# A change to a kernel

A Trainium2 kernel in Tile. Each change is traced through the code before it is run; then its result is given, and at the end why.

## The inputs

From the reference program:

~~~python
D_MODEL = 1024
BATCH = 1
SEQ = 512
DEPTH = 1
GRID_W = 64
CTX_LEN = 256
EPS = 1e-6
N_MOD = 6
HG_HEADS = 8
HG_DK = 128
HG_DV = 128
HG_WIDTH = HG_HEADS * HG_DK
HG_CHUNK = 32
CONV_WIDTH = D_MODEL
CONV_K = 3
N_HEADS = 16
N_KV_HEADS = 4
HEAD_DIM = 64
GQA_GROUP = N_HEADS // N_KV_HEADS
ATTN_WIDTH = N_HEADS * HEAD_DIM
KV_WIDTH = N_KV_HEADS * HEAD_DIM
Q_BLOCK = 128
ROPE_THETA = 10000.0
ATTN_SCALE = HEAD_DIM ** -0.5
N_BRANCHES = 3
IN_SPLITS = (HG_WIDTH,) * 5 + (CONV_WIDTH,) * 3 + (ATTN_WIDTH, KV_WIDTH, KV_WIDTH) + (D_MODEL,) * N_BRANCHES
IN_WIDTH = 5 * HG_WIDTH + 3 * CONV_WIDTH + ATTN_WIDTH + 2 * KV_WIDTH + N_BRANCHES * D_MODEL
N_EXPERTS = 16
EXPERT_FF = 1024
CAPACITY_FACTOR = 2
kernel_name = 'hybrid_diffusion_hgrn2_conv_gqa_ecmoe'
_drawn_inputs = setup_inputs
def setup_inputs(seed: int = 0) -> dict:
    key = jax.random.key(seed)
    ks = jax.random.split(key, 23)
    def nrm(k, shape, scale):
        return jax.random.normal(k, shape, jnp.float32) * scale
    return {
        'x': nrm(ks[0], (BATCH, SEQ, D_MODEL), 1.0),
        'c': nrm(ks[1], (BATCH, D_MODEL), 1.0),
        'ctx': nrm(ks[2], (BATCH, CTX_LEN, D_MODEL), 1.0),
        'c_ctx': nrm(ks[3], (D_MODEL,), 1.0),
        'ada_w': nrm(ks[4], (DEPTH, D_MODEL, N_MOD * D_MODEL), 0.5 * D_MODEL ** -0.5),
        'ada_b': nrm(ks[5], (DEPTH, N_MOD * D_MODEL), 0.02),
        'norm1_g': 1.0 + nrm(ks[6], (DEPTH, D_MODEL), 0.1),
        'norm2_g': 1.0 + nrm(ks[7], (DEPTH, D_MODEL), 0.1),
        'w_in': nrm(ks[8], (DEPTH, D_MODEL, IN_WIDTH), D_MODEL ** -0.5),
        'hg_lb_logits': nrm(ks[9], (DEPTH, 2, HG_WIDTH), 1.0),
        'hg_norm_g': 1.0 + nrm(ks[10], (DEPTH, HG_WIDTH), 0.1),
        'conv_w': nrm(ks[11], (DEPTH, CONV_K, CONV_WIDTH), CONV_K ** -0.5),
        'q_norm_g': 1.0 + nrm(ks[12], (DEPTH, HEAD_DIM), 0.1),
        'k_norm_g': 1.0 + nrm(ks[13], (DEPTH, HEAD_DIM), 0.1),
        'w_proj_a': nrm(ks[14], (DEPTH, HG_WIDTH, D_MODEL), HG_WIDTH ** -0.5),
        'w_proj_b': nrm(ks[15], (DEPTH, CONV_WIDTH, D_MODEL), CONV_WIDTH ** -0.5),
        'w_proj_c': nrm(ks[16], (DEPTH, ATTN_WIDTH, D_MODEL), ATTN_WIDTH ** -0.5),
        'w_out': nrm(ks[17], (DEPTH, D_MODEL, D_MODEL), D_MODEL ** -0.5),
        'router_w': nrm(ks[18], (DEPTH, D_MODEL, N_EXPERTS), D_MODEL ** -0.5),
        'w_gate': nrm(ks[19], (DEPTH, N_EXPERTS, D_MODEL, EXPERT_FF), D_MODEL ** -0.5),
        'w_up': nrm(ks[20], (DEPTH, N_EXPERTS, D_MODEL, EXPERT_FF), D_MODEL ** -0.5),
        'w_down': nrm(ks[21], (DEPTH, N_EXPERTS, EXPERT_FF, D_MODEL), EXPERT_FF ** -0.5),
        'final_norm_g': 1.0 + nrm(ks[22], (D_MODEL,), 0.1),
    }
def setup_inputs(seed=0):
    import zlib
    import numpy as np
    out = dict(_drawn_inputs(seed))
    spreads = {}
    factors = {'ctx': 7.296,
     'c_ctx': 3.165,
     'norm2_g': 3.078,
     'hg_norm_g': 4.908,
     'q_norm_g': 8.0,
     'k_norm_g': 8.0}
    for name, (base, spread) in spreads.items():
        noise = np.random.default_rng([zlib.crc32(name.encode()), seed]).standard_normal(out[name].shape)
        drawn = base * np.exp(spread * noise) if base else spread * noise
        out[name] = jnp.asarray(drawn.astype(out[name].dtype))
    for name, factor in factors.items():
        out[name] = (out[name] * factor).astype(out[name].dtype)
    return out
~~~

## The kernel

This version passes the check below. Parts that the changes do not touch are left out, as marked.

~~~python
from contextlib import ExitStack
import numpy as np
import concourse.bass as bass
import concourse.tile as tile
from concourse import mybir
F32 = mybir.dt.float32
F32R = mybir.dt.float32r
U8 = mybir.dt.uint8
AF = mybir.ActivationFunctionType
OP = mybir.AluOpType
AX = mybir.AxisListType
PSUM = bass.MemoryType.PSUM
D = 1024
S = 512
CT = 256
NT = CT + S
KC = D // 128
HEADS = 8
EPS = 1e-6
W_Q, W_ZF, W_ZB, W_I, W_G, W_P5, W_P6, W_P7 = (i * 1024 for i in range(8))
W_AQ = 8192
W_AK = 9216
W_AV = 9472
W_GATE = 9728
NE = 16
CAP = 64
RING = 17
RA = 7
RB = 15
class Stop(Exception):
    pass
def body(tc, x, ctx, cvec, ada_w, ada_b, n1g, n2g, hgn, convw, qg, kg, fng, w_in, w_pa, w_pb, w_pc, w_out,
         router, w_gate, w_up, w_down, ident_d, masks_d, cos_d, sin_d, iota_d, out, dbg=None, stop=None, es=None):
    nc = tc.nc
    act, dve, pool, pe, sp = nc.scalar, nc.vector, nc.gpsimd, nc.tensor, nc.sync
    dbg = dbg or {}
    def opn(name, side="left", space=None, bufs=1, **kw):
        e = ExitStack()
        if space is None:
            p = e.enter_context(tc.tile_pool(name=name, bufs=bufs, side=side, **kw))
        else:
            p = e.enter_context(tc.tile_pool(name=name, bufs=bufs, space=space, **kw))
        es.push(lambda *a, e=e: e.close())
        return p, e
    def dump(name, src):
        if name in dbg:
            sp.dma_start(dbg[name], src)
    const, const_e = opn("const")
    ident = const.tile([128, 128], F32, name="ident")
    identr = const.tile([128, 128], F32R, name="identr")
    eps = const.tile([128, 1], F32, name="eps")
    ones = const.tile([128, 128], F32, name="ones")
    gac = const.tile([128, KC], F32, name="gac")
    gfc = const.tile([128, KC], F32, name="gfc")
    masks = const.tile([128, 8, 128], U8, name="masks")
    iota = const.tile([128, 64], F32, name="iota")
    vecs = const.tile([128, 8, 8], F32, name="vecs")
    ab = const.tile([128, 2, 2, 8], F32, name="ab")
    ab2 = const.tile([128, 2, 8], F32, name="ab2")
    modT = const.tile([128, 4, 4, 2], F32, name="modT")
    rt = const.tile([128, KC, NE], F32, name="rt")
    ps, ps_e = opn("ps", space=PSUM, bufs=2)
    def split(hi, lo, src):
        act.activation(hi, src, AF.Copy)
        dve.tensor_sub(lo, src, hi)
    sp.dma_start(ident, ident_d)
    act.dma_start(vecs[:, 0], n1g)
    act.dma_start(vecs[:, 1], n2g)
# ... lines 69 to 71 left out
    dve.memset(ones, 1.0)
    dve.tensor_copy(identr, ident)
    ws, ws_e = opn("ws", bufs=2)
    oTp, oT_e = opn("oTp")
    oK = oTp.tile([128, 4, D], F32, name="oK")
    sso = oTp.tile([128, HEADS, 4], F32, name="sso")
    hlp, hl_e = opn("hlp")
    hH = hlp.tile([128, KC, S], F32R, name="hH")
    hL = hlp.tile([128, KC, S], F32R, name="hL")
    hcp, hc_e = opn("hcp")
    cH = hcp.tile([128, KC, CT], F32R, name="cH")
    cL = hcp.tile([128, KC, CT], F32R, name="cL")
    st, st_e = opn("st", side="right")
    cs = st.tile([128, KC, 2], F32, name="cs")
    sp.dma_start(cs, cvec)
    sc = const.tile([128, KC, 32], F32, name="sc")
    dve.memset(sc, 0.0)
    sg0 = st.tile([128, KC, 2], F32, name="sg0")
    act.activation(sg0, cs, AF.Sigmoid)
    dve.tensor_mul(sc[:, :, 0:2], cs, sg0)
    xin = st.tile([128, 6, D], F32, name="xin")
# ... lines 93 to 96 left out
    def ada_start(g, tmp, psum, tag):
        adab = tmp.tile([128, 512], F32, name="adab")
        dve.memset(adab, 0.0)
        for j in range(4):
            for r in range(2):
                act.dma_start(adab[32 * j + r:32 * j + r + 1], ada_b[:, g, j])
        return g, adab, psum.tile([128, 512], F32, name=tag)
    def ada_step(job, k, w):
        g, adab, p = job
        sp.dma_start(w, ada_w[k * 128:(k + 1) * 128, g * 2048:(g + 1) * 2048])
        for j in range(4):
            pe.matmul(p[32 * j:32 * j + 32], sc[:, k], w[:, j * 512:(j + 1) * 512],
                      start=k == 0, stop=k == KC - 1)
    def ada_end(job, tmp):
        g, adab, p = job
        m = tmp.tile([128, 512], F32, name=f"mod{g}")
        dve.tensor_add(m, p, adab)
        pt = ps.tile([128, 4, 128], F32, name="d")
        for c in range(4):
            pe.transpose(pt[:, c], m[:, c * 128:(c + 1) * 128], ident)
        dve.tensor_copy(modT, pt.rearrange("p c (j r) -> p c j r", r=32)[:, :, :, 0:2])
        return m
    def wraw():
        return ws.tile([128, 2048], F32, name="raw", bufs=3)
    ss = st.tile([128, 6], F32, name="ss")
    xnT = st.tile([128, KC, NT], F32, name="xnT")
    for t in range(6):
        junk = st.tile([128, D], F32, name="junk")
        act.activation(junk, xin[:, t], AF.Square, accum_out=ss[:, t:t + 1])
    act.activation(ss, ss, AF.Sqrt, scale=1.0 / D, bias=eps)
    dve.reciprocal(ss, ss)
    for t in range(6):
        dve.tensor_scalar(xin[:, t], xin[:, t], ss[:, t:t + 1], None, op0=OP.mult)
    pst, pst_e = opn("pst", space=PSUM, bufs=4)
    for k in range(KC):
        for t0, n in ((0, 2), (2, 4)):
            pt = pst.tile([128, 4, 128], F32, name="pt")
            for t in range(n):
                pe.transpose(pt[:, t], xin[:, t0 + t, k * 128:(k + 1) * 128], ident)
            dve.tensor_copy(xnT[:, k, t0 * 128:(t0 + n) * 128], pt[:, 0:n].rearrange("p t c -> p (t c)"))
    pst_e.close()
    mkf = st.tile([128, 8, 128], F32, name="mkf")
    turn = [0]
    def adaw():
        turn[0] ^= 1
        return st.tile([128, 2048], F32, name="adaw", bufs=2) if turn[0] else wraw()
    job = ada_start(0, st, ps, "d")
    for k in range(KC):
        ada_step(job, k, adaw())
    ada_end(job, st)
    for r in range(2):
# ... lines 148 to 150 left out
        a_v = ab[:, r, 0].rearrange("p (j c) -> p j c", j=2)
        dve.scalar_tensor_tensor(a_v, sc_v, 1.0, g_v, op0=OP.add, op1=OP.mult)
        dve.tensor_copy(ab[:, r, 1].rearrange("p (j c) -> p j c", j=2), sh_v)
    for k in range(KC):
        for hi, lo, o, n, r in ((cH, cL, 0, CT, 1), (hH, hL, CT, S, 0)):
            hf = st.tile([128, S], F32, name="hf", bufs=2)
            dve.tensor_scalar(hf[:, :n], xnT[:, k, o:o + n], ab[:, r, 0, k:k + 1], ab[:, r, 1, k:k + 1],
                              op0=OP.mult, op1=OP.add)
            split(hi[:, k], lo[:, k], hf[:, :n])
    first = [None]
    def small_loads():
        sp.dma_start(mkf, masks_d)
        sp.dma_start(iota, iota_d)
        sp.dma_start(rt, router)
        pool.tensor_copy(masks, mkf)
    last_w = [None]
    def wblock(src, c0):
        raw = ws.tile([128, KC, 256], F32, name="raw", bufs=3)
        last_w[0] = sp.dma_start(raw, src[:, c0:c0 + 256].rearrange("(k p) n -> p k n", p=128))
        wh = ws.tile([128, KC, 256], F32R, name="wh")
        wl = ws.tile([128, KC, 256], F32R, name="wl")
        split(wh, wl, raw)
        return wh, wl
    def mm3(p, lh, ll, rh, rl):
        for k in range(KC):
            pe.matmul(p, lh(k), rh(k), start=k == 0, stop=False)
            pe.matmul(p, lh(k), rl(k), start=False, stop=False)
            pe.matmul(p, ll(k), rh(k), start=False, stop=k == KC - 1)
    def cols(w, i):
        return (lambda k: w[0][:, k, i * 128:(i + 1) * 128]), (lambda k: w[1][:, k, i * 128:(i + 1) * 128])
    def lat_T(w, i, act_h=None, act_l=None):
        p = ps.tile([128, 512], F32, name="d")
        a, b = act_h if act_h is not None else hH, act_l if act_l is not None else hL
        mm3(p, *cols(w, i), lambda k: a[:, k], lambda k: b[:, k])
        return p
    def ctx_T(w, i):
        p = ps.tile([128, 512], F32, name="d")
        mm3(p[:, :CT], *cols(w, i), lambda k: cH[:, k], lambda k: cL[:, k])
        return p
    def tok(w, t, p):
        h, l, o = (cH, cL, t * 128) if t < 2 else (hH, hL, (t - 2) * 128)
        mm3(p, lambda k: h[:, k, o:o + 128], lambda k: l[:, k, o:o + 128],
            lambda k: w[0][:, k], lambda k: w[1][:, k])
    first[0] = wblock(w_in, W_I)
    small_loads()
    st_e.close()
    if stop == "A":
        dump("hH", hH.bitcast(F32)); dump("hL", hL.bitcast(F32)); dump("cH", cH.bitcast(F32))
        raise Stop
    bp, b_e = opn("bp", side="right", reuse_waits="tile")
    bT = bp.tile([128, KC, S], F32, name="bT")
    hg, hg_e = opn("hg", side="right", reuse_waits="tile")
    pc, pc_e = opn("pc", space=PSUM, bufs=3)
    def hgrn_head(h, v, tt, kk, qq, qs):
        A = hg.tile([128, 4, 128], F32, name="A", bufs=2)
        ksum = hg.tile([128, S + 2], F32, name="kc", bufs=2)[:, 0:S]
        pool.tensor_add(ksum, kk[:, 0, CT:], kk[:, 1, CT:])
        p = pc.tile([128, 4, 128], F32, name="lv")
        for c in range(4):
            s = slice(c * 128, (c + 1) * 128)
            pe.matmul(p[:, c], ksum[:, s], qs[:, s], start=True, stop=True)
        act.activation(A, p, AF.Copy)
        W = S
        qo = qq.offset
        for lv in range(7):
            m = 1 << lv
            def pairs(ap):
                return ap.rearrange("p (n two m) -> p n two m", two=2, m=m)
            kc = hg.tile([128, S + 2], F32, name="kc", bufs=2)[:, 0:S]
            act.activation(pairs(kc),
                           bass.AP(tensor=kk.tensor, offset=kk.offset + CT,
                                   ap=[list(kk.ap[0]), [2 * m, S // (2 * m)], [NT + m, 2], [1, m]]), AF.Copy)
            p = pc.tile([128, 4, 128], F32, name="lv")
            for c in range(4):
                q_mix = bass.AP(tensor=qq.tensor, offset=qo + c * 128,
                                ap=[list(qq.ap[0]), [2 * m, 64 // m], [W + m, 2], [1, m]])
                pe.matmul(p[:, c], kc[:, c * 128:(c + 1) * 128], q_mix, start=True, stop=True)
            dve.copy_predicated(A, masks[:, lv:lv + 1].to_broadcast([128, 4, 128]), p)
            tf, tb = pairs(tt[:, 0]), pairs(tt[:, 1])
            n2 = NT // (2 * m)
            nq = S // (2 * m)
            nx = CT // (2 * m)
            kf, kb = pairs(kk[:, 0]), pairs(kk[:, 1])
            qb, qf = pairs(qq[:, 0]), pairs(qq[:, 1])
            dve.tensor_mul(qf[:, :, 1], qf[:, :, 1], tf[:, nx:, 0, 0:1].to_broadcast([128, nq, m]))
            dve.tensor_mul(qb[:, :, 0], qb[:, :, 0], tb[:, nx:, 1, 0:1].to_broadcast([128, nq, m]))
            dve.tensor_mul(kf[:, :, 0], kf[:, :, 0], tf[:, :, 1, 0:1].to_broadcast([128, n2, m]))
            pool.tensor_mul(kb[:, :, 1], kb[:, :, 1], tb[:, :, 0, 0:1].to_broadcast([128, n2, m]))
            ta = tt.rearrange("p d (n two m) -> p (d n) two m", two=2, m=m)
            dve.tensor_mul(ta[:, :, 0, 0:1], ta[:, :, 0, 0:1], ta[:, :, 1, 0:1])
        order = [(0, 0), (0, 1), (0, 2), (0, 3), (0, 4), (1, 1), (1, 0), (1, 5), (1, 4), (1, 3)]
        state = {}
        cur = {0: None, 1: None}
        for i0 in (0, 5):
            for j0, n in ((0, 4), (4, 1)):
                seg = order[i0 + j0:i0 + j0 + n]
                pk = pc.tile([128, 4, 128], F32, name="mi")
                for i, (d, c) in enumerate(seg):
                    pe.transpose(pk[:, i], kk[:, d, c * 128:(c + 1) * 128], ident)
                kt = hg.tile([128, 4, 128], F32, name="kt", bufs=1)
                act.activation(kt[:, :n], pk[:, :n], AF.Copy)
                pv = pc.tile([128, 4, 128], F32, name="mi")
                for i, (d, c) in enumerate(seg):
                    pe.matmul(pv[:, i], kt[:, i], v[:, c], start=True, stop=True)
                for i, (d, c) in enumerate(seg):
                    sn = hg.tile([128, 128], F32, name=f"S{d}", bufs=5)
# ... lines 257 to 264 left out
        po = pc.tile([128, 4, 128], F32, name="mi")
# ... lines 266 to 271 left out
        for c in range(4):
            jk = hg.tile([128, 128], F32, name="jk")
            act.activation(jk, po[:, c], AF.Square, accum_out=sso[:, h, c:c + 1])
    for r in range(4):
        w = first[0] or wblock(w_in, W_I + r * 256)
        first[0] = None
        vs = [hg.tile([128, 6, 128], F32, name="v", bufs=3) for _ in range(2)]
        if r:
            for t in range(0, 6, 2):
                p = ps.tile([128, 2, 256], F32, name="d")
                tok(w, t, p[:, 0])
                tok(w, t + 1, p[:, 1])
                for i in range(2):
                    act.activation(vs[i][:, t:t + 2], p[:, :, i * 128:i * 128 + 128], AF.Copy)
        else:
            pt = [pc.tile([128, 512], F32, name="mi") for _ in range(3)] + \
                 [pc.tile([128, 512], F32, name="lv") for _ in range(3)]
            for k in range(KC):
                for t in range(6):
                    h_, l_, o = (cH, cL, t * 128) if t < 2 else (hH, hL, (t - 2) * 128)
                    hs, ls = h_[:, k, o:o + 128], l_[:, k, o:o + 128]
                    q = pt[t][:, :256]
                    pe.matmul(q, hs, w[0][:, k], start=k == 0, stop=False)
                    pe.matmul(q, hs, w[1][:, k], start=False, stop=False)
                    pe.matmul(q, ls, w[0][:, k], start=False, stop=k == KC - 1)
            for t in range(6):
                for i in range(2):
                    act.activation(vs[i][:, t], pt[t][:, i * 128:i * 128 + 128], AF.Copy)
        hd = []
        for i in range(2):
            tt = hg.tile([128, 2, NT], F32, name="tt", bufs=3)
            kk = hg.tile([128, 2, NT], F32, name="kk", bufs=3)
            qq = hg.tile([128, 2, S], F32, name="qq", bufs=3)
            hd.append((tt, kk, qq))
        for d, c0 in ((0, W_ZF), (1, W_ZB)):
            w = wblock(w_in, c0 + r * 256)
            for i in range(2):
                tt, kk, qq = hd[i]
                p = lat_T(w, i)
                act.activation(tt[:, d, CT:], p, AF.Sigmoid)
                act.activation(kk[:, d, CT:], p, AF.Sigmoid, scale=-1.0)
                p = ctx_T(w, i)
                act.activation(tt[:, d, :CT], p[:, :CT], AF.Sigmoid)
                act.activation(kk[:, d, :CT], p[:, :CT], AF.Sigmoid, scale=-1.0)
        w = wblock(w_in, W_Q + r * 256)
        for i in range(2):
            tt, kk, qq = hd[i]
            p = lat_T(w, i)
            qs = hg.tile([128, S], F32, name="qs", bufs=1)
            act.activation(qs, p, AF.Copy)
            dve.tensor_mul(qq[:, 1], qs, tt[:, 0, CT:])
            dve.tensor_mul(qq[:, 0], qs, tt[:, 1, CT:])
            hgrn_head(2 * r + i, vs[i], tt, kk, qq, qs)
    act.activation(sso, sso, AF.Sqrt, scale=1.0 / 128, bias=eps)
    dve.reciprocal(sso, sso)
    def conv(i, tmp, tag):
        w6 = wblock(w_in, W_P6 + i * 256)
        for c in range(2):
            p = lat_T(w6, c)
            act.activation(bT[:, 2 * i + c], p, AF.Copy)
        w7 = wblock(w_in, W_P7 + i * 256)
        for c in range(2):
            k = 2 * i + c
            p = lat_T(w7, c)
            u = tmp.tile([128, S + 2], F32, name=tag, bufs=2)
            pool.memset(u[:, 0:1], 0.0)
            pool.memset(u[:, S + 1:S + 2], 0.0)
            dve.tensor_mul(u[:, 1:S + 1], p, bT[:, k])
            dve.tensor_scalar(bT[:, k], u[:, 0:S], vecs[:, 3, k:k + 1], None, op0=OP.mult)
            for j in (1, 2):
                dve.scalar_tensor_tensor(bT[:, k], u[:, j:j + S], vecs[:, 3 + j, k:k + 1], bT[:, k],
                                         op0=OP.mult, op1=OP.add)
        w5 = wblock(w_in, W_P5 + i * 256)
        for c in range(2):
            p = lat_T(w5, c)
            dve.tensor_mul(bT[:, 2 * i + c], p, bT[:, 2 * i + c])
    conv(0, hg, "kc")
    conv(1, hg, "kc")
# ... lines 350 to 355 left out
    cT = cb.tile([128, KC, S], F32, name="cT")
    kv, kv_e = opn("kv", side="right", reuse_waits="tile")
    kn = kv.tile([128, 6, 4, 64], F32, name="kn")
    va = kv.tile([128, 6, 256], F32, name="va")
    ropeq = kv.tile([128, 4, 4, 32], F32, name="ropeq")
    ropek = kv.tile([128, 4, 4, 32], F32, name="ropek")
    gk = kv.tile([128, 64], F32, name="gk")
    kt_, kt_e = opn("ktmp", side="right", reuse_waits="tile")
    cst = kt_.tile([128, 2, 4, 32], F32, name="cst")
    gq = kt_.tile([128, 64], F32, name="gq")
    act.dma_start(cst[:, 0], cos_d)
    act.dma_start(cst[:, 1], sin_d)
    act.dma_start(gq, bass.AP(tensor=qg.tensor, offset=qg.offset, ap=[[0, 128], [1, 64]]))
    act.dma_start(gk, bass.AP(tensor=kg.tensor, offset=kg.offset, ap=[[0, 128], [1, 64]]))
    dve.tensor_scalar(gq, gq, 0.125, None, op0=OP.mult)
    for tab, g in ((ropeq, gq), (ropek, gk)):
        for i, (cs_i, par) in enumerate(((0, 0), (1, 1), (1, 0), (0, 1))):
            dve.tensor_mul(tab[:, i], cst[:, cs_i], g[:, None, par::2].to_broadcast([128, 4, 32]))
    w = wblock(w_in, W_AK)
    kf = kt_.tile([128, 6, 4, 64], F32, name="kf")
    ssk = kt_.tile([128, 6, 4], F32, name="ssk")
    for t in range(0, 6, 2):
        p = ps.tile([128, 2, 256], F32, name="d")
        tok(w, t, p[:, 0])
        tok(w, t + 1, p[:, 1])
        act.activation(kf[:, t:t + 2].rearrange("p t h d -> p t (h d)"), p, AF.Copy)
        sq = kt_.tile([128, 2, 4, 64], F32, name="sq", bufs=2)
        act.activation(sq.rearrange("p t h d -> p t (h d)"), p, AF.Square)
        dve.tensor_reduce(ssk[:, t:t + 2], sq, axis=AX.X, op=OP.add)
    act.activation(ssk, ssk, AF.Sqrt, scale=1.0 / 64, bias=eps)
    dve.reciprocal(ssk, ssk)
    def rope(out_v, in_v, tab, nt, tmp, nh=4):
        shape = [128, nt, nh, 32]
        x1, x2 = in_v[:, :, :, 0::2], in_v[:, :, :, 1::2]
        tb = [tab[:, i][:, :, None, :].to_broadcast(shape) for i in range(4)]
        ta = [tmp.tile(shape, F32, name=f"rope{i}") for i in range(4)]
        dve.tensor_mul(ta[0], x1, tb[0])
        pool.tensor_mul(ta[1], x2, tb[1])
        dve.tensor_sub(out_v[:, :, :, 0:32], ta[0], ta[1])
        dve.tensor_mul(ta[2], x1, tb[2])
        pool.tensor_mul(ta[3], x2, tb[3])
        dve.tensor_add(out_v[:, :, :, 32:64], ta[2], ta[3])
    dve.tensor_mul(kf, kf, ssk[:, :, :, None].to_broadcast([128, 6, 4, 64]))
    for par in range(2):
        dve.tensor_mul(kn[:, 0:2, :, par * 32:par * 32 + 32], kf[:, 0:2, :, par::2],
                       gk[:, None, None, par::2].to_broadcast([128, 2, 4, 32]))
    rope(kn[:, 2:6], kf[:, 2:6], ropek, 4, kt_)
    w = wblock(w_in, W_AV)
    for t in range(0, 6, 2):
        p = ps.tile([128, 2, 256], F32, name="d")
        tok(w, t, p[:, 0])
        tok(w, t + 1, p[:, 1])
        act.activation(va[:, t:t + 2], p, AF.Copy)
    kt_e.close()
    hc_e.close()
    at, at_e = opn("at", side="right", reuse_waits="tile")
    psc, psc_e = opn("psc", space=PSUM, bufs=2)
    for g in range(4):
        kst = at.tile([128, 2, NT], F32R, name="kst")
        for t0 in (0, 3):
            ksp = at.tile([128, 3, 2, 128], F32R, name="spl", bufs=2)
            src = kn[:, t0:t0 + 3, g, :]
            for r in range(2):
                act.activation(ksp[:, :, 0, r * 64:r * 64 + 64], src, AF.Copy)
                dve.tensor_sub(ksp[:, :, 1, r * 64:r * 64 + 64], src, ksp[:, :, 0, 0:64])
            for hl in range(2):
                p = psc.tile([128, 4, 128], F32R, name="tp")
                for t in range(3):
                    pe.transpose(p[:, t], ksp[:, t, hl], identr)
                act.activation(kst[:, hl, t0 * 128:(t0 + 3) * 128],
                               p[:, 0:3].rearrange("p t c -> p (t c)").bitcast(F32), AF.Copy)
        w = wblock(w_in, W_AQ + g * 256)
        qst = at.tile([128, 4, S], F32R, name="qst")
        for half in range(2):
            p = ps.tile([128, 2, 256], F32, name="d")
            tok(w, 2 + 2 * half, p[:, 0])
            tok(w, 3 + 2 * half, p[:, 1])
            qf = at.tile([128, 2, 4, 64], F32, name="qf")
            act.activation(qf.rearrange("p t h d -> p t (h d)"), p, AF.Copy)
            sq = at.tile([128, 2, 4, 64], F32, name="qsq")
            act.activation(sq.rearrange("p t h d -> p t (h d)"), p, AF.Square)
            ssq = at.tile([128, 2, 4], F32, name="ssq", bufs=2)
            dve.tensor_reduce(ssq, sq, axis=AX.X, op=OP.add)
            act.activation(ssq, ssq, AF.Sqrt, scale=1.0 / 64, bias=eps)
            dve.reciprocal(ssq, ssq)
            dve.tensor_mul(qf, qf, ssq[:, :, :, None].to_broadcast([128, 2, 4, 64]))
            qo = at.tile([128, 2, 4, 64], F32, name="qsq")
            rope(qo, qf, ropeq[:, :, 2 * half:2 * half + 2], 2, at)
            qsp = at.tile([128, 2, 4, 128], F32R, name="spl", bufs=2)
            split(qsp[:, :, :, 0:64], qsp[:, :, :, 64:128], qo)
            for hp in range(2):
                p = psc.tile([128, 4, 128], F32R, name="tp")
                for h2 in range(2):
                    for t in range(2):
                        pe.transpose(p[:, 2 * h2 + t], qsp[:, t, 2 * hp + h2], identr)
                act.activation(qst[:, 2 * hp:2 * hp + 2, half * 256:half * 256 + 256],
                               p.rearrange("p (h t) c -> p h (t c)", t=2).bitcast(F32), AF.Copy)
        for hp in range(2):
            den = at.tile([128, 4, 2], F32, name="den", bufs=2)
            for qt in range(4):
                pts = []
                for hh in range(2):
                    h = 2 * hp + hh
                    p = psc.tile([128, 2, 512], F32, name="sc")
                    ql = qst[:, h, qt * 128:qt * 128 + 128]
                    for b, n in ((0, 512), (1, 256)):
                        pe.matmul(p[:, b, :n], ql, kst[:, 0, b * 512:b * 512 + n], start=True, stop=False)
                        pe.matmul(p[:, b, :n], ql, kst[:, 1, b * 512:b * 512 + n], start=False, stop=True)
                    pf = p.rearrange("p a b -> p (a b)")[:, :NT]
                    mx = at.tile([128, 1], F32, name="mx", bufs=4)
                    dve.tensor_reduce(mx, pf, axis=AX.X, op=OP.max, negate=True)
                    e = at.tile([128, NT], F32, name="e", bufs=2)
                    act.activation(e, pf, AF.Exp, bias=mx, accum_out=den[:, qt, hh:hh + 1])
                    pt = at.tile([128, 6, 128], F32, name="pt", bufs=4)
                    for t0, n in ((0, 4), (4, 2)):
                        tp = psc.tile([128, 4, 128], F32, name="tp")
                        for t in range(n):
                            pe.transpose(tp[:, t], e[:, (t0 + t) * 128:(t0 + t + 1) * 128], ident)
                        if t0:
                            dve.tensor_copy(pt[:, t0:t0 + n], tp[:, :n])
                        else:
                            act.activation(pt[:, t0:t0 + n], tp[:, :n], AF.Copy)
                    pts.append(pt)
                av = psc.tile([128, 128], F32, name="tp")
                for t in range(6):
                    for hh in range(2):
                        pe.matmul(av[hh * 64:hh * 64 + 64], va[:, t, g * 64:g * 64 + 64], pts[hh][:, t],
                                  start=t == 0, stop=t == 5)
                dve.tensor_copy(cT[:, 2 * g + hp, qt * 128:qt * 128 + 128], av)
            dve.reciprocal(den, den)
            tp = psc.tile([128, 4, 128], F32, name="tp")
            for qt in range(4):
                rx = at.tile([128, 2, 64], F32, name="rx", bufs=2)
                dve.tensor_copy(rx, den[:, qt, :, None].to_broadcast([128, 2, 64]))
                pe.transpose(tp[:, qt], rx.rearrange("p a b -> p (a b)"), ident)
            dve.tensor_mul(cT[:, 2 * g + hp], cT[:, 2 * g + hp], tp.rearrange("p a b -> p (a b)"))
        if g in (1, 2):
            conv(g + 1, at, "u")
# ... lines 494 to 496 left out
    if stop == "C":
        dump("cT", cT)
        dump("bT", bT)
        raise Stop
# ... lines 501 to 504 left out
    def column(src, put):
        p = pl.tile([128, KC], F32, name="tp")
        for k in range(KC):
            pe.matmul(p[:, k:k + 1], src[:, k * 128:(k + 1) * 128], ones[:, 0:1], start=True, stop=True)
        put(p)
    def ada_more():
        if not todo:
            return
        g, k = todo.pop(0)
        w = wraw()
        sp.dma_start(w, ada_w[k * 128:(k + 1) * 128, g * 2048:(g + 1) * 2048])
        if k == 0:
            accs[g] = acp.tile([128, 2048], F32, name="acc")
            ab_r = acp.tile([1, 2048], F32, name="abr")
            act.dma_start(ab_r, ada_b[:, g].rearrange("o j n -> o (j n)"))
            dve.tensor_scalar(accs[g], w, sc[:, k, 0:1], None, op0=OP.mult)
            dve.tensor_add(accs[g][0:1], accs[g][0:1], ab_r)
        else:
            dve.scalar_tensor_tensor(accs[g], w, sc[:, k, 0:1], accs[g], op0=OP.mult, op1=OP.add)
        if k == KC - 1:
            lo, hi = accs[g][:, 0:1024], accs[g][:, 1024:2048]
            if g == 1:
                column(lo, lambda p: dve.tensor_copy(gac, p))
                column(hi, lambda p: dve.tensor_copy(ab2[:, 1], p))
            else:
                column(lo, lambda p: dve.scalar_tensor_tensor(ab2[:, 0], p, 1.0, vecs[:, 1], op0=OP.add,
                                                              op1=OP.mult))
                column(hi, lambda p: dve.tensor_copy(gfc, p))
    yp, y_e = opn("yp", reuse_waits="tile")
    y = yp.tile([128, KC, S], F32, name="y")
    brp, br_e = opn("brp", reuse_waits="tile", bufs=KC)
    sgp, sg_e = opn("sgp", reuse_waits="tile", bufs=2)
    def br_tiles(get):
        hs, ls = [], []
        for k in range(KC):
            h = brp.tile([128, S], F32R, name="brh")
            l = brp.tile([128, S], F32R, name="brl")
            split(h, l, get(k))
            hs.append(h)
            ls.append(l)
        return hs, ls
    def branch(b, w_p, get):
        hs = ls = None
        for j2 in range(4):
# ... lines 549 to 552 left out
            for i in range(2):
                p = lat_T(wg, i)
                sg = sgp.tile([128, S], F32, name="sg")
# ... lines 556 to 560 left out
            for i in range(2):
                j = 2 * j2 + i
                p = ps.tile([128, 512], F32, name="d")
# ... lines 564 to 575 left out
    x1 = xp.tile([128, 4, D], F32, name="x1")
    fn = xp.tile([128, D], F32, name="fn")
    act.dma_start(fn, bass.AP(tensor=fng.tensor, offset=fng.offset, ap=[[0, 128], [1, D]]))
    gsp, gs_e = opn("gsp", side="right", reuse_waits="tile")
    gs = gsp.tile([128, HEADS, S], F32, name="gs")
    for j2 in range(4):
        w = wblock(w_in, W_G + j2 * 256)
        for i in range(2):
            h = 2 * j2 + i
            p = lat_T(w, i)
            sg = sgp.tile([128, S], F32, name="sg")
            act.activation(sg, p, AF.Sigmoid)
            dve.tensor_mul(gs[:, h], sg, p)
    def a_lat(h):
        v = oK[:, :, h * 128:(h + 1) * 128]
        dve.tensor_mul(v, v, sso[:, h, :, None].to_broadcast([128, 4, 128]))
        p = pl.tile([128, 4, 128], F32, name="tp")
        for c in range(4):
            pe.transpose(p[:, c], v[:, c], ident)
        dve.scalar_tensor_tensor(gs[:, h], p.rearrange("p a b -> p (a b)"), vecs[:, 2, h:h + 1], gs[:, h],
                                 op0=OP.mult, op1=OP.mult)
        return gs[:, h]
# ... lines 598 to 600 left out
    gb_f = xp.tile([128, D], F32, name="gb_f")
    wo, wo_e = opn("wo", side="right", reuse_waits="tile")
    gb_a = wo.tile([128, D], F32, name="gb_a")
    for col, dst in ((gac, gb_a), (gfc, gb_f)):
        for h in range(2):
            p = ps.tile([128, 4, 128], F32, name="d")
            for c in range(4):
                dg = wo.tile([128, 128], F32, name="dg", bufs=2)
# ... lines 609 to 617 left out
    ssp = wo.tile([128, 4, 4], F32, name="ssp")
    ss2 = xp.tile([128, 4], F32, name="ss2")
    aff = xp.tile([128, 4, NE], F32, name="aff")
    ra = wo.tile([128, KC, NE], F32, name="ra")
    dve.tensor_mul(ra, rt, ab2[:, 0, :, None].to_broadcast([128, KC, NE]))
    rb = wo.tile([128, NE], F32, name="rb")
    pb = ps.tile([128, 512], F32, name="d")
# ... lines 625 to 628 left out
    lg = [pr_.tile([128, NE], F32, name=f"lg{t}") for t in range(4)]
    pend = []
    def partial_logits(j2, t):
        tp = pr_.tile([128, 2, 2, 128], F32, name="tp", bufs=2)
        for kk in range(2):
            for i in range(2):
                pe.transpose(tp[:, kk, i], x1[:, t + i, j2 * 256 + kk * 128:j2 * 256 + kk * 128 + 128], ident)
        xT = wo.tile([128, 2, 2, 128], F32, name="xT", bufs=3)
        act.activation(xT, tp, AF.Copy)
        for i in range(2):
            for kk in range(2):
                k = 2 * j2 + kk
                pe.matmul(lg[t + i], xT[:, kk, i], ra[:, k], start=k == 0, stop=k == KC - 1)
    for j2 in range(4):
        w = wblock(w_out, j2 * 256)
        cs_ = slice(j2 * 256, j2 * 256 + 256)
        xr = wo.tile([128, 4, 256], F32, name="xr", bufs=2)
        act.dma_start(xr, x[:, cs_].rearrange("(t p) n -> p t n", p=128))
        for t in range(0, 4, 2):
            p = ps.tile([128, 2, 256], F32, name="d")
# ... lines 649 to 652 left out
            xt = wo.tile([128, 2, 256], F32, name="xt", bufs=2)
# ... lines 654 to 658 left out
            for i in range(2):
                jk = wo.tile([128, 256], F32, name="jk", bufs=2)
                act.activation(jk, x1[:, t + i, cs_], AF.Square, accum_out=ssp[:, t + i, j2:j2 + 1])
    partial_logits(*pend.pop())
    dve.tensor_reduce(ss2, ssp, axis=AX.X, op=OP.add)
# ... lines 664 to 687 left out
    def more(n):
        for mat, e, kk in wsrc[len(loaded):len(loaded) + n]:
            t = rings[len(loaded) % RING].tile([128, 2, D], F32, name="mw")
            sp.dma_start(t, mat[e, kk * 256:kk * 256 + 256].rearrange("(a p) f -> p a f", p=128))
            loaded.append(t)
# ... lines 693 to 695 left out
    wsel = sm.tile([128, NE // 2], F32, name="wsel")
    slot = sm.tile([128, 4, NE], F32, name="slot")
    rp, rp_e = opn("rp", side="right", reuse_waits="tile")
    mx = rp.tile([128, 4], F32, name="rmx")
    dve.tensor_reduce(mx, aff, axis=AX.X, op=OP.max)
    dve.tensor_sub(aff, aff, mx[:, :, None].to_broadcast([128, 4, NE]))
    act.activation(aff, aff, AF.Exp)
    dve.tensor_reduce(mx, aff, axis=AX.X, op=OP.add)
    dve.reciprocal(mx, mx)
    dve.tensor_mul(aff, aff, mx[:, :, None].to_broadcast([128, 4, NE]))
    pa = ps.tile([128, S], F32, name="d")
    for t in range(4):
        pe.transpose(pa[:NE, t * 128:(t + 1) * 128], aff[:, t], ident)
    wk = rp.tile([NE, S], F32, name="wk")
    dve.tensor_copy(wk, pa[:NE])
    for r in range(CAP // 8):
        m8 = rp.tile([NE, 8], F32, name="m8", bufs=2)
        dve.max(m8, wk)
        dve.match_replace(wk, m8, wk, -1.0)
    msk = rp.tile([NE, S], F32, name="msk")
    dve.tensor_scalar(msk, wk, 0.0, None, op0=OP.is_lt)
    one16 = rp.tile([NE, S], F32, name="one16")
    pool.memset(one16, 1.0)
    pos = rp.tile([NE, S], F32, name="pos")
    dve.tensor_tensor_scan(pos, one16, msk, 0.0, OP.mult, OP.add)
    dve.tensor_mul(pos, pos, msk)
    pp_ = ps.tile([128, 4, NE], F32, name="d")
# ... lines 723 to 734 left out
    acc = mo.tile([128, 4, D], F32, name="moe")
    def gather(pr):
        e0 = 2 * pr
        oh = mo.tile([128, 4, 2, CAP], F32R, name="oh", bufs=2)
# ... lines 739 to 741 left out
        ohs = mo.tile([128, 4, 2 * CAP], F32, name="ohs", bufs=2)
        dve.tensor_mul(ohs, ohf, ss2[:, :, None].to_broadcast([128, 4, 2 * CAP]))
        xT = mo.tile([128, KC, 2 * CAP], F32, name="xT", bufs=2)
        for k4 in range(2):
            p = ps.tile([128, 4, 128], F32, name="d")
# ... lines 747 to 752 left out
        pw = ps.tile([128, NE], F32, name="d")
# ... lines 754 to 761 left out
    def nxt():
        t = loaded[used[0]]
        used[0] += 1
        return t
    for pr in range(NE // 2):
        xT, oh = xs[pr]
        pg = pm.tile([128, 2, 512], F32, name="pg")
        pu = pm.tile([128, 2, 512], F32, name="pu")
        py = pm.tile([128, 2, 512], F32, name="py")
# ... lines 771 to 782 left out
        hid = mo.tile([128, D], F32, name="hid")
        act.activation(hid, pg.rearrange("p a b -> p (a b)"), AF.Silu)
        dve.tensor_mul(hid, hid, pu.rearrange("p a b -> p (a b)"))
        hT = mo.tile([128, KC, 128], F32, name="hT")
        for h4 in range(2):
            tp = ps.tile([128, 4, 128], F32, name="d")
# ... lines 789 to 801 left out
        oT_t = mo.tile([128, S], F32R, name="ohT")
        tp = ps.tile([128, 4, 128], F32R, name="d")
# ... lines 804 to 806 left out
        yt = mo.tile([128, D], F32, name="hid")
        yH = mo.tile([128, D], F32R, name="yH")
        yL = mo.tile([128, D], F32R, name="yL")
# ... lines 810 to 816 left out
        for t in range(4):
            for hf_ in range(2):
                sl = slice(hf_ * 512, hf_ * 512 + 512)
                p = ps.tile([128, 512], F32, name="d")
# ... lines 821 to 827 left out
    for t in range(4):
        jk = mo.tile([128, D], F32, name="hid")
        sf = mo.tile([128, 1], F32, name="sf", bufs=4)
# ... lines 831 to 835 left out
def layout(inp):
    f = {k: np.ascontiguousarray(np.asarray(v)) for k, v in inp.items()}
    def pp(v):
        return v.reshape(8, 128).T
# ... lines 840 to 872 left out
    a["iota_d"] = np.tile(np.arange(1, 65, dtype=np.float32), (128, 1))
    return {k: np.ascontiguousarray(v) for k, v in a.items()}
_ORDER = ["x", "ctx", "cvec", "ada_w", "ada_b", "n1g", "n2g", "hgn", "convw", "qg", "kg", "fng", "w_in", "w_pa",
          "w_pb", "w_pc", "w_out", "router", "w_gate", "w_up", "w_down", "ident_d", "masks_d", "cos_d", "sin_d",
          "iota_d"]
def kernel(**inputs):
# ... lines 879 to 883 left out
    for n in _ORDER:
        arrays[f"in_{n}_dram"] = lay[n]
        args[n] = nc.dram_tensor(f"in_{n}_dram", lay[n].shape, mybir.dt.from_np(lay[n].dtype),
                                 kind="ExternalInput").ap()
    args["out"] = nc.dram_tensor("out_0_dram", (1, S, D), F32, kind="ExternalOutput").ap()
# ... lines 889 to 894 left out
~~~

## The check

Each version is built for the chip and then run in the instruction-level simulator with its race detector on. The run must end, and the outputs must be finite and agree with the reference within bounds. A version can fail by a data race, a semaphore race, a deadlock, NaN or inf, wrong values, a read of memory that it has not written, or a refusal by the build. The simulator fills memory that was never written with NaN and refuses most reads of bytes that still belong to an earlier tile. Tile gives a tile its slot at its first write; tiles of one tag take their slots in the order in which the code first writes them, while other ready work may be reordered; a deadlock over slots is found when the kernel is built.

## Change 1, to the kernel above

~~~diff
--- before.py
+++ after.py
@@ -27,6 +27,7 @@
 RING = 17
 RA = 7
 RB = 15
+MANUAL = {mybir.EngineType.PE}
 class Stop(Exception):
     pass
 def body(tc, x, ctx, cvec, ada_w, ada_b, n1g, n2g, hgn, convw, qg, kg, fng, w_in, w_pa, w_pb, w_pc, w_out,
@@ -171,11 +172,15 @@
         wl = ws.tile([128, KC, 256], F32R, name="wl")
         split(wh, wl, raw)
         return wh, wl
-    def mm3(p, lh, ll, rh, rl):
+    def mm3_steps(p, lh, ll, rh, rl):
         for k in range(KC):
             pe.matmul(p, lh(k), rh(k), start=k == 0, stop=False)
             pe.matmul(p, lh(k), rl(k), start=False, stop=False)
             pe.matmul(p, ll(k), rh(k), start=False, stop=k == KC - 1)
+            yield
+    def mm3(*a):
+        for _ in mm3_steps(*a):
+            pass
     def cols(w, i):
         return (lambda k: w[0][:, k, i * 128:(i + 1) * 128]), (lambda k: w[1][:, k, i * 128:(i + 1) * 128])
     def lat_T(w, i, act_h=None, act_l=None):
@@ -183,13 +188,21 @@
         a, b = act_h if act_h is not None else hH, act_l if act_l is not None else hL
         mm3(p, *cols(w, i), lambda k: a[:, k], lambda k: b[:, k])
         return p
+    def lat_T_steps(w, i):
+        p = ps.tile([128, 512], F32, name="d")
+        for _ in mm3_steps(p, *cols(w, i), lambda k: hH[:, k], lambda k: hL[:, k]):
+            yield 2
+        return p
     def ctx_T(w, i):
         p = ps.tile([128, 512], F32, name="d")
         mm3(p[:, :CT], *cols(w, i), lambda k: cH[:, k], lambda k: cL[:, k])
         return p
     def tok(w, t, p):
+        for _ in tok_steps(w, t, p):
+            pass
+    def tok_steps(w, t, p):
         h, l, o = (cH, cL, t * 128) if t < 2 else (hH, hL, (t - 2) * 128)
-        mm3(p, lambda k: h[:, k, o:o + 128], lambda k: l[:, k, o:o + 128],
+        return mm3_steps(p, lambda k: h[:, k, o:o + 128], lambda k: l[:, k, o:o + 128],
             lambda k: w[0][:, k], lambda k: w[1][:, k])
     first[0] = wblock(w_in, W_I)
     small_loads()
@@ -324,16 +337,15 @@
             hgrn_head(2 * r + i, vs[i], tt, kk, qq, qs)
     act.activation(sso, sso, AF.Sqrt, scale=1.0 / 128, bias=eps)
     dve.reciprocal(sso, sso)
-    def conv(i, tmp, tag):
-        w6 = wblock(w_in, W_P6 + i * 256)
+    def conv6(i, w):
         for c in range(2):
-            p = lat_T(w6, c)
+            p = yield from lat_T_steps(w, c)
             act.activation(bT[:, 2 * i + c], p, AF.Copy)
-        w7 = wblock(w_in, W_P7 + i * 256)
+    def conv7(i, w, tmp, tag, bufs):
         for c in range(2):
             k = 2 * i + c
-            p = lat_T(w7, c)
-            u = tmp.tile([128, S + 2], F32, name=tag, bufs=2)
+            p = yield from lat_T_steps(w, c)
+            u = tmp.tile([128, S + 2], F32, name=tag, bufs=bufs)
             pool.memset(u[:, 0:1], 0.0)
             pool.memset(u[:, S + 1:S + 2], 0.0)
             dve.tensor_mul(u[:, 1:S + 1], p, bT[:, k])
@@ -341,12 +353,31 @@
             for j in (1, 2):
                 dve.scalar_tensor_tensor(bT[:, k], u[:, j:j + S], vecs[:, 3 + j, k:k + 1], bT[:, k],
                                          op0=OP.mult, op1=OP.add)
-        w5 = wblock(w_in, W_P5 + i * 256)
+    def conv5(i, w):
         for c in range(2):
-            p = lat_T(w5, c)
+            p = yield from lat_T_steps(w, c)
             dve.tensor_mul(bT[:, 2 * i + c], p, bT[:, 2 * i + c])
-    conv(0, hg, "kc")
-    conv(1, hg, "kc")
+    def conv_items(i, tmp, tag, bufs):
+        return [(W_P6 + i * 256, lambda w: conv6(i, w)), (W_P7 + i * 256, lambda w: conv7(i, w, tmp, tag, bufs)),
+                (W_P5 + i * 256, lambda w: conv5(i, w))]
+    class Filler:
+        def __init__(self, items):
+            self.items, self.cur, self.credit = list(items), None, 0.0
+            self.w = wblock(w_in, self.items[0][0])
+        def fill(self, amount):
+            self.credit += amount
+            while self.credit > 0 and (self.cur or self.items):
+                if self.cur is None:
+                    w, fn = self.w, self.items.pop(0)[1]
+                    self.cur = fn(w)
+                    self.w = wblock(w_in, self.items[0][0]) if self.items else None
+                try:
+                    self.credit -= next(self.cur)
+                except StopIteration:
+                    self.cur = None
+        def drain(self):
+            self.fill(1e9)
+    Filler(conv_items(0, hg, "kc", 2) + conv_items(1, hg, "kc", 2)).drain()
     hg_e.close()
     pc_e.close()
     if stop == "B":
@@ -358,11 +389,11 @@
     kn = kv.tile([128, 6, 4, 64], F32, name="kn")
     va = kv.tile([128, 6, 256], F32, name="va")
     ropeq = kv.tile([128, 4, 4, 32], F32, name="ropeq")
-    ropek = kv.tile([128, 4, 4, 32], F32, name="ropek")
-    gk = kv.tile([128, 64], F32, name="gk")
     kt_, kt_e = opn("ktmp", side="right", reuse_waits="tile")
     cst = kt_.tile([128, 2, 4, 32], F32, name="cst")
     gq = kt_.tile([128, 64], F32, name="gq")
+    gk = kt_.tile([128, 64], F32, name="gk")
+    ropek = kt_.tile([128, 4, 4, 32], F32, name="ropek")
     act.dma_start(cst[:, 0], cos_d)
     act.dma_start(cst[:, 1], sin_d)
     act.dma_start(gq, bass.AP(tensor=qg.tensor, offset=qg.offset, ap=[[0, 128], [1, 64]]))
@@ -410,8 +441,9 @@
     hc_e.close()
     at, at_e = opn("at", side="right", reuse_waits="tile")
     psc, psc_e = opn("psc", space=PSUM, bufs=2)
-    for g in range(4):
-        kst = at.tile([128, 2, NT], F32R, name="kst")
+    ksts, qsts, dens = {}, {}, {}
+    def keys(g):
+        kst = at.tile([128, 2, NT], F32R, name="kst", bufs=2)
         for t0 in (0, 3):
             ksp = at.tile([128, 3, 2, 128], F32R, name="spl", bufs=2)
             src = kn[:, t0:t0 + 3, g, :]
@@ -424,12 +456,16 @@
                     pe.transpose(p[:, t], ksp[:, t, hl], identr)
                 act.activation(kst[:, hl, t0 * 128:(t0 + 3) * 128],
                                p[:, 0:3].rearrange("p t c -> p (t c)").bitcast(F32), AF.Copy)
-        w = wblock(w_in, W_AQ + g * 256)
-        qst = at.tile([128, 4, S], F32R, name="qst")
+                yield 0.4
+        ksts[g] = kst
+    def queries(g, w):
+        yield from keys(g)
+        qst = at.tile([128, 4, S], F32R, name="qst", bufs=2)
         for half in range(2):
             p = ps.tile([128, 2, 256], F32, name="d")
-            tok(w, 2 + 2 * half, p[:, 0])
-            tok(w, 3 + 2 * half, p[:, 1])
+            for i in range(2):
+                for _ in tok_steps(w, 2 + 2 * half + i, p[:, i]):
+                    yield 1
             qf = at.tile([128, 2, 4, 64], F32, name="qf")
             act.activation(qf.rearrange("p t h d -> p t (h d)"), p, AF.Copy)
             sq = at.tile([128, 2, 4, 64], F32, name="qsq")
@@ -443,6 +479,10 @@
             rope(qo, qf, ropeq[:, :, 2 * half:2 * half + 2], 2, at)
             qsp = at.tile([128, 2, 4, 128], F32R, name="spl", bufs=2)
             split(qsp[:, :, :, 0:64], qsp[:, :, :, 64:128], qo)
+            pend = qsp
+            if half == 0:
+                first_half = qsp
+        for half, qsp in ((0, first_half), (1, pend)):
             for hp in range(2):
                 p = psc.tile([128, 4, 128], F32R, name="tp")
                 for h2 in range(2):
@@ -450,47 +490,74 @@
                         pe.transpose(p[:, 2 * h2 + t], qsp[:, t, 2 * hp + h2], identr)
                 act.activation(qst[:, 2 * hp:2 * hp + 2, half * 256:half * 256 + 256],
                                p.rearrange("p (h t) c -> p h (t c)", t=2).bitcast(F32), AF.Copy)
-        for hp in range(2):
-            den = at.tile([128, 4, 2], F32, name="den", bufs=2)
-            for qt in range(4):
-                pts = []
-                for hh in range(2):
-                    h = 2 * hp + hh
-                    p = psc.tile([128, 2, 512], F32, name="sc")
-                    ql = qst[:, h, qt * 128:qt * 128 + 128]
-                    for b, n in ((0, 512), (1, 256)):
-                        pe.matmul(p[:, b, :n], ql, kst[:, 0, b * 512:b * 512 + n], start=True, stop=False)
-                        pe.matmul(p[:, b, :n], ql, kst[:, 1, b * 512:b * 512 + n], start=False, stop=True)
-                    pf = p.rearrange("p a b -> p (a b)")[:, :NT]
-                    mx = at.tile([128, 1], F32, name="mx", bufs=4)
-                    dve.tensor_reduce(mx, pf, axis=AX.X, op=OP.max, negate=True)
-                    e = at.tile([128, NT], F32, name="e", bufs=2)
-                    act.activation(e, pf, AF.Exp, bias=mx, accum_out=den[:, qt, hh:hh + 1])
-                    pt = at.tile([128, 6, 128], F32, name="pt", bufs=4)
-                    for t0, n in ((0, 4), (4, 2)):
-                        tp = psc.tile([128, 4, 128], F32, name="tp")
-                        for t in range(n):
-                            pe.transpose(tp[:, t], e[:, (t0 + t) * 128:(t0 + t + 1) * 128], ident)
-                        if t0:
-                            dve.tensor_copy(pt[:, t0:t0 + n], tp[:, :n])
-                        else:
-                            act.activation(pt[:, t0:t0 + n], tp[:, :n], AF.Copy)
-                    pts.append(pt)
-                av = psc.tile([128, 128], F32, name="tp")
-                for t in range(6):
-                    for hh in range(2):
-                        pe.matmul(av[hh * 64:hh * 64 + 64], va[:, t, g * 64:g * 64 + 64], pts[hh][:, t],
-                                  start=t == 0, stop=t == 5)
-                dve.tensor_copy(cT[:, 2 * g + hp, qt * 128:qt * 128 + 128], av)
+                yield 0.7
+        qsts[g] = qst
+    units = [(g, hp, qt, hh) for g in range(4) for hp in range(2) for qt in range(4) for hh in range(2)]
+    ev, pv = {}, {}
+    def scores(u):
+        g, hp, qt, hh = units[u]
+        if qt == 0 and hh == 0:
+            dens[g, hp] = at.tile([128, 4, 2], F32, name="den", bufs=2)
+        p = psc.tile([128, 2, 512], F32, name="sc")
+        ql = qsts[g][:, 2 * hp + hh, qt * 128:qt * 128 + 128]
+        for b, n in ((0, 512), (1, 256)):
+            pe.matmul(p[:, b, :n], ql, ksts[g][:, 0, b * 512:b * 512 + n], start=True, stop=False)
+            pe.matmul(p[:, b, :n], ql, ksts[g][:, 1, b * 512:b * 512 + n], start=False, stop=True)
+        pf = p.rearrange("p a b -> p (a b)")[:, :NT]
+        mx = at.tile([128, 1], F32, name="mx", bufs=4)
+        dve.tensor_reduce(mx, pf, axis=AX.X, op=OP.max, negate=True)
+        e = at.tile([128, NT], F32, name="e", bufs=2)
+        act.activation(e, pf, AF.Exp, bias=mx, accum_out=dens[g, hp][:, qt, hh:hh + 1])
+        ev[u] = e
+    def turn_probs(u):
+        e = ev.pop(u)
+        pt = at.tile([128, 6, 128], F32, name="pt", bufs=4)
+        for t0, n in ((0, 4), (4, 2)):
+            tp = psc.tile([128, 4, 128], F32, name="tp")
+            for t in range(n):
+                pe.transpose(tp[:, t], e[:, (t0 + t) * 128:(t0 + t + 1) * 128], ident)
+            if t0:
+                dve.tensor_copy(pt[:, t0:t0 + n], tp[:, :n])
+            else:
+                act.activation(pt[:, t0:t0 + n], tp[:, :n], AF.Copy)
+        pv[u] = pt
+    def values(u):
+        g, hp, qt, _ = units[u]
+        pts = [pv.pop(u - 1), pv.pop(u)]
+        av = psc.tile([128, 128], F32, name="tp")
+        for t in range(6):
+            for hh in range(2):
+                pe.matmul(av[hh * 64:hh * 64 + 64], va[:, t, g * 64:g * 64 + 64], pts[hh][:, t],
+                          start=t == 0, stop=t == 5)
+        dve.tensor_copy(cT[:, 2 * g + hp, qt * 128:qt * 128 + 128], av)
+        if qt == 3:
+            den = dens[g, hp]
             dve.reciprocal(den, den)
             tp = psc.tile([128, 4, 128], F32, name="tp")
-            for qt in range(4):
+            for q in range(4):
                 rx = at.tile([128, 2, 64], F32, name="rx", bufs=2)
-                dve.tensor_copy(rx, den[:, qt, :, None].to_broadcast([128, 2, 64]))
-                pe.transpose(tp[:, qt], rx.rearrange("p a b -> p (a b)"), ident)
+                dve.tensor_copy(rx, den[:, q, :, None].to_broadcast([128, 2, 64]))
+                pe.transpose(tp[:, q], rx.rearrange("p a b -> p (a b)"), ident)
             dve.tensor_mul(cT[:, 2 * g + hp], cT[:, 2 * g + hp], tp.rearrange("p a b -> p (a b)"))
-        if g in (1, 2):
-            conv(g + 1, at, "u")
+    def q_item(g):
+        return W_AQ + g * 256, lambda w: queries(g, w)
+    c2, c3 = conv_items(2, at, "u", 1), conv_items(3, at, "u", 1)
+    Filler([q_item(0)]).drain()
+    fl = Filler([q_item(1), c2[0], q_item(2), c2[1], q_item(3), c2[2]] + c3)
+    with tc.manual_schedule(engines=MANUAL):
+        scores(0)
+        scores(1)
+        for u in range(len(units)):
+            fl.fill(2.2)
+            turn_probs(u)
+            if u + 2 < len(units):
+                scores(u + 2)
+            if u % 2 == 0 and u:
+                fl.fill(1.2)
+                values(u - 1)
+            fl.fill(2.2)
+        values(len(units) - 1)
+        fl.drain()
     at_e.close()
     kv_e.close()
     psc_e.close()
~~~

### Trace

1. Inventory, in diff order.
   - `MANUAL` names the PE engine.
   - `mm3` becomes a generator `mm3_steps` with a wrapper; `tok_steps` and `lat_T_steps` (PSUM tag `d`) follow.
   - `conv` is split into `conv6/7/5`, fed by `Filler`, which holds one weight block ahead (`raw`, `wh`, `wl`).
   - `ropek` and `gk` move from pool `kv` to `ktmp`.
   - `keys`/`queries` become generators; `kst` and `qst` get `bufs=2`; the query transposes move after both halves.
   - The attention loop becomes `scores`, `turn_probs` and `values` over 64 units; tag `u` gets one buffer.
   - The loop runs in `tc.manual_schedule(engines=MANUAL)` with `fl.fill(...)` between the units.

2. Generators. `mm3` exhausts `mm3_steps`, and `tok` exhausts `tok_steps`, so older callers emit the same matmuls with the same start/stop flags. `lat_T_steps` returns `p` through `yield from`. The code after the eighth yield (the evacuation) runs on the next `next()`. Nothing is lost, because `drain` continues to StopIteration.

3. `gk` and `ropek` in `ktmp`. Are they read after `kt_e.close()`? The printed readers are the table loop, the `kn[:, 0:2]` multiply and `rope(kn[:, 2:6], ..., ropek, ...)`, all ahead of the close. `ropeq` stays in `kv` for `queries`. Closed.

4. First conv pass. `Filler(conv_items(0, ...) + conv_items(1, ...)).drain()` takes block `w`, then loads the next block before using the current one. That is two live `wh`/`wl` pairs against `bufs=2`. The load of a third comes when the first item has ended and all its readers are emitted. Closed. The order P6, P7, P5 per i is kept, so `bT` is written before it is read.

5. PSUM banks in the attention phase: `d` 2, `tp` 2, `sc` 2 x 2 = 4, which makes 8 banks. It fits exactly.

6. Unit pipeline. `scores(0)` and `scores(1)` take e0 and e1. `turn_probs(0)` reads e0, then `scores(2)` takes its slot. `pt`, four slots: at u=2, pt0 to pt2 are live and `values(1)` frees pt0 and pt1; at u=4, pt2 to pt4 are live. The last `values(63)` follows the loop. These rotate cleanly. `values(u - 1)` at even u pairs units u-2 and u-1, which share g, hp and qt and differ in hh. Correct.

7. Filler costs. `queries` yields 4 x 0.4 = 1.6 in `keys`, 4 x 8 x 1 = 32 in the token matmuls and 4 x 0.7 = 2.8 in the transposes: 36.4. Each conv item yields 2 x 8 x 2 = 32. The item list q1, c2[0], q2, c2[1], q3, c2[2], c3 gives these cumulative ends: 36.4, 68.4, 104.8, 136.8, 173.2, 205.2, 301.2. Credit added is 4.4 per unit, plus 1.2 for each even u above 0.

8. Are `ksts[g]` and `qsts[g]` set before `scores` needs them? `scores(16)` is called in trip u=14 with credit 61.6 + 7.2 + 2.2 = 71.0 > 36.4. `scores(32)`, u=30: 132 + 16.8 + 2.2 = 151 > 104.8. `scores(48)`, u=46: 202.4 + 26.4 + 2.2 = 231 > 173.2. No key is missing.

9. The reverse question: is `keys(g)` emitted too early, while the slot it needs still has readers to come? `kst` has two slots. kst2 needs the slot of kst0, last read by `scores(15)` in trip u=13. q2 starts once c2[0] ends at 68.4. The first fill of u=13 reaches 66.6 and runs the last conv6 step (credit -1.8). Then `scores(15)` is emitted; the second fill reaches 68.8 and q2 starts. So its writes follow every reader of kst0. This closes by less than one fill.

10. kst3 needs the slot of kst1, since kst2 is live in the other one. The last readers of kst1 are units 30 and 31, emitted as `scores(30)` in u=28 and `scores(31)` in u=29. q3 starts when c2[1] ends at 136.8.
    - End of u=26: 27 x 4.4 + 13 x 1.2 = 134.4.
    - First fill of u=27: 136.6; the last conv7 step runs (consumed 136.8, credit -0.2).
    - Then `turn_probs(27)` and `scores(29)`.
    - Second fill of u=27: 138.8, credit 2.0. StopIteration ends conv7, and q3 starts. Its four `keys` yields cost 1.6, leaving 0.4, so one token step runs as well.

    All of `keys(3)` is therefore emitted before `scores(30)` and `scores(31)`. The margin of 2.0 is far beyond float rounding.

11. Following that order on PE. `keys(3)` emits four groups `p = psc.tile([128, 4, 128], F32R, name="tp")`: three `pe.transpose`, then `act.activation(kst[:, hl, ...], ...)`. The first such activation is the first write of kst3, so it waits for kst1's release.
    - Group 1 fills one `tp` slot; its evacuation waits for the kst3 slot.
    - Group 2 fills the other `tp` slot; its evacuation waits too.
    - Group 3 needs a `tp` slot, which only the evacuation of group 1 or group 2 frees.
    - kst1 is released only after the PE matmuls of `scores(30)` and `scores(31)`, which come after group 3 in program order.

    If PE keeps program order, group 3 waits for group 1's copy, the copy for kst1, and kst1 for matmuls behind group 3. That is a cycle.

12. Could something break the cycle? With free reordering, `scores(30)` and `scores(31)` need no `tp`: their `sc` slots come free through the exps of units 28 and 29, whose `e` slots were freed by `turn_probs(26)` and `turn_probs(27)`. So a reordering scheduler could hoist them. But the loop is under `with tc.manual_schedule(engines=MANUAL)` with PE in the set, whose plain meaning is that PE follows the written order. The Trainium skill's TensorE page gives the hardware only an LDWEIGHTS pull-ahead, while MATMULs stay in program order, so the chip would not break the cycle either.

13. Remaining places. `spl` holds exactly two `qsp` tiles across the delayed transposes, both slots, and both `ksp` tiles precede them. In conv7, `u` with one buffer serialises its two c trips through vector reads that need no later PE work. `den` has two slots for hp pairs, and the old one is finished at `values` of qt 3, before the pair after next begins. No other fault appears.

14. Weighing: data order and values look sound, since the new accesses go through Tile's tracking. The slot cycle at `keys(3)` follows from the fixed credit arithmetic, on every schedule that keeps PE in written order. It would be met at the build, ahead of any simulated value. The forecast is a deadlock; the residual doubt is whether the manual context really pins PE order.

Verdict before the run: it deadlocks (chance of passing: 17 in 100).

### Result

The version deadlocked.

~~~text
DeadlockException: Deadlock detected!
Tile kst_5961 (needed by I-5971, InstActivation from kernel.py::457) is waiting for a slot of tag 'kst' (without tag= or offset=, a tile's tag is its name) of pool 'at' (bufs=2); all of that tag's slots are held by kst_4631, kst_5275.
Tile wh_6375 (needed by I-6377, InstActivation from kernel.py::65) is waiting for a slot of tag 'wh' (without tag= or offset=, a tile's tag is its name) of pool 'ws' (bufs=2); all of that tag's slots are held by wh_5689, wh_5957.
Tile tp_5982 (needed by I-5983, InstMatmult from kernel.py::456) is waiting for a slot of tag 'tp' (without tag= or offset=, a tile's tag is its name) of pool 'psc' (bufs=2); all of that tag's slots are held by tp_5967, tp_5972.
Tile u_7090 (needed by I-7091, InstMemset from kernel.py::349) is waiting for a slot of tag 'u' (without tag= or offset=, a tile's tag is its name) of pool 'at' (bufs=1); all of that tag's slots are held by u_6984.
Tile raw_7466 (needed by I-7467, InstDMACopy from kernel.py::170) is waiting for a slot of tag 'raw' (without tag= or offset=, a tile's tag is its name) of pool 'ws' (bufs=3); all of that tag's slots are held by raw_6373, raw_6609, raw_6850.
If the tiles on a line above must be live at the same time, raise bufs= for their tag or give some of them another tag.
  line 956, in kernel: with tile.TileContext(nc) as tc:
~~~

## Trying a fix

Steps 10 and 11 found it: `kst_5961` is kst3, kept out by `kst_4631` (kst1) and `kst_5275`; `tp_5982` is group 3, behind `tp_5967` and `tp_5972`. A repair must emit `scores(31)` before `q_item(3)`; swapping it with `c2[2]` costs no memory.

~~~diff
--- before.py
+++ after.py
@@ -544,5 +544,5 @@
     c2, c3 = conv_items(2, at, "u", 1), conv_items(3, at, "u", 1)
     Filler([q_item(0)]).drain()
-    fl = Filler([q_item(1), c2[0], q_item(2), c2[1], q_item(3), c2[2]] + c3)
+    fl = Filler([q_item(1), c2[0], q_item(2), c2[1], c2[2], q_item(3)] + c3)
     with tc.manual_schedule(engines=MANUAL):
         scores(0)
~~~

`q_item(3)` now starts at 168.8. Credit is 166.6 after the first fill of u=33, so `scores(31)`, emitted in u=29, precedes it. It ends at 205.2, below the 231 available before `scores(48)` in u=46. P6, P7, P5 keep their order, and each weight block still has its slot. No tile grows. The remaining risk is a space or ordering fault which the deadlock hid. Chance of passing: 82 in 100.

The patched version passed the check.

The run confirms the reordered list for the check; it was not run on a chip. The patch cures the fault and gives up only an early `q_item(3)`. "A repair must emit `scores(31)` before `q_item(3)`" is too strong: a third `kst` buffer, if it fitted, would let the copies proceed too. `q_item(2)`, which still starts just one fill after `scores(15)`, needs no mending, but any cost change there needs a recount.

## Why change 1 failed

A rotating slot may be taken again only where its old tile's last reader does not stand, on an engine kept in order, behind work that waits for the new tile. This follows from Tile's slot release together with the written PE order. Before the change, one `for g in range(4)` loop finished a group's attention before it wrote the next group's `kst`, so even one buffer sufficed.

On a chip. The build stops while the instructions are being ordered, so no program exists and nothing reaches a chip.

The trace in hindsight. The forecast was right, and by the real cause. Steps 10 and 11 decided it and hold, and the credits of step 8 hold on a recount.

Step 12 left open whether `manual_schedule` keeps PE in written order. The runs bear that reading out: the build stopped although reordering could have hoisted `scores(30)` and `scores(31)`, and the patched version, which changes only the item order, passed. No second fault appeared, as step 13 expected.

To carry over. When work is interleaved by a credit count under a fixed engine order, compute for each buffered tile both that its producer is done before its first reader and that no earlier reader of its slot stands, on that engine, behind work that waits, directly or through another slot, for the new tile. Emitting those readers before the new tile's first write is the simple way to have that, though more than the rule asks.
